# Hand-over from the memory key/value projection to the first feed-forward phase: staging buffers, last transpose, final store waits

A Trainium2 kernel in raw Bass, reviewed for correctness before it was run.

## The reference

~~~python
import math
import jax
import jax.numpy as jnp
from jax import lax
import numpy as np
D_MODEL = 1024
BATCH = 1
SEQ = 1024
DEPTH = 1
DEC_BATCH = 8
DEC_SEQ = 16
PAST_LEN = 1024
CHUNK = 64
A_PAST_CHUNKS = 8
A_BAND = A_PAST_CHUNKS + 1
A_REACH = A_PAST_CHUNKS * CHUNK
N_HEADS_A = 8
HEAD_DIM_A = 64
WIDTH_A = N_HEADS_A * HEAD_DIM_A
REL_CLIP = 128
N_HEADS_B = 4
HEAD_DIM_B = 128
WIDTH_B = N_HEADS_B * HEAD_DIM_B
CONV_W = 4
B_CONV_DIM = 3 * WIDTH_B
N_HEADS_X = 4
HEAD_DIM_X = D_MODEL // N_HEADS_X
N_MEM = 256
D_FF = 2816
EPS = 1e-6
OFF_A = 0
OFF_B = OFF_A + 3 * WIDTH_A
OFF_Z = OFF_B + B_CONV_DIM
OFF_BETA = OFF_Z + WIDTH_B
OFF_DECAY = OFF_BETA + N_HEADS_B
OFF_GATE = OFF_DECAY + N_HEADS_B
N_IN = OFF_GATE + 2 * D_MODEL
kernel_name = 'hybrid_stream_band_attn_gated_delta_step'
def rmsnorm(x, g):
    xf = x.astype(jnp.float32)
    y = xf * lax.rsqrt(jnp.mean(xf * xf, axis=-1, keepdims=True) + EPS)
    return (y * g.astype(jnp.float32)).astype(x.dtype)
def l2norm(x):
    xf = x.astype(jnp.float32)
    return (xf * lax.rsqrt(jnp.sum(xf * xf, axis=-1, keepdims=True) + EPS)).astype(x.dtype)
def swiglu_ffn(x, g, w_gate, w_up, w_down):
    h = rmsnorm(x, g)
    return (jax.nn.silu(h @ w_gate) * (h @ w_up)) @ w_down
def rel_bias(table, d):
    idx = jnp.clip(d, -REL_CLIP, REL_CLIP) + REL_CLIP
    return table[:, idx].astype(jnp.float32)
def band_attention_prompt(q, k, v, table):
    bsz, s, h, dh = q.shape
    nc = s // CHUNK
    pad = ((0, 0), (A_REACH, 0), (0, 0), (0, 0))
    kp = jnp.pad(k, pad)
    vp = jnp.pad(v, pad)
    krel = jnp.arange(A_BAND * CHUNK) - A_REACH
    qrel = jnp.arange(CHUNK)
    bias = rel_bias(table, qrel[:, None] - krel[None, :])
    scale = HEAD_DIM_A ** -0.5
    def one_chunk(c):
        start = c * CHUNK
        qc = lax.dynamic_slice_in_dim(q, start, CHUNK, axis=1)
        kb = lax.dynamic_slice_in_dim(kp, start, A_BAND * CHUNK, axis=1)
        vb = lax.dynamic_slice_in_dim(vp, start, A_BAND * CHUNK, axis=1)
        sc = jnp.einsum('bqhd,bkhd->bhqk', qc, kb).astype(jnp.float32) * scale + bias
        valid = (start + krel) >= 0
        sc = jnp.where(valid[None, None, None, :], sc, -jnp.inf)
        p = jax.nn.softmax(sc, axis=-1).astype(v.dtype)
        return jnp.einsum('bhqk,bkhd->bqhd', p, vb)
    out = lax.map(one_chunk, jnp.arange(nc))
    return out.transpose(1, 0, 2, 3, 4).reshape(bsz, s, h, dh)
def band_attention_sample(q, k_new, v_new, k_cache, v_cache, table):
    t = q.shape[1]
    p_len = k_cache.shape[1]
    kk = jnp.concatenate([k_cache, k_new], axis=1)
    vv = jnp.concatenate([v_cache, v_new], axis=1)
    kpos = jnp.concatenate([jnp.arange(-p_len, 0), jnp.arange(t)])
    bias = rel_bias(table, jnp.arange(t)[:, None] - kpos[None, :])
    sc = jnp.einsum('bqhd,bkhd->bhqk', q, kk).astype(jnp.float32) * (HEAD_DIM_A ** -0.5) + bias
    p = jax.nn.softmax(sc, axis=-1).astype(vv.dtype)
    return jnp.einsum('bhqk,bkhd->bqhd', p, vv)
def causal_conv(x, prev, w):
    t = x.shape[1]
    xp = jnp.concatenate([prev, x], axis=1)
    y = xp[:, 0:t] * w[0]
    for j in range(1, CONV_W):
        y = y + xp[:, j:j + t] * w[j]
    return jax.nn.silu(y), xp[:, -(CONV_W - 1):]
def gated_delta_rule(q, k, v, g, beta, s0, blk):
    bsz, t, h, dk = q.shape
    dv = v.shape[-1]
    n = t // blk
    f32 = jnp.float32
    def blocks(a):
        return a.astype(f32).reshape(bsz, n, blk, h, -1).transpose(1, 0, 3, 2, 4)
    qc, kc, vc = blocks(q), blocks(k), blocks(v)
    gc = jnp.cumsum(blocks(g[..., None])[..., 0], axis=-1)
    bc = blocks(beta[..., None])[..., 0]
    incl = jnp.tril(jnp.ones((blk, blk), bool))
    strict = jnp.tril(jnp.ones((blk, blk), bool), -1)
    decay = jnp.exp(jnp.where(incl, gc[..., :, None] - gc[..., None, :], -jnp.inf))
    kbeta = kc * bc[..., None]
    a_mat = jnp.where(strict, jnp.einsum('nbhid,nbhjd->nbhij', kbeta, kc) * decay, 0.0) + jnp.eye(blk, dtype=f32)
    rhs = jnp.concatenate([vc * bc[..., None], kbeta * jnp.exp(gc)[..., None]], axis=-1)
    sol = lax.linalg.triangular_solve(a_mat, rhs, left_side=True, lower=True, unit_diagonal=True)
    u, w = sol[..., :dv], sol[..., dv:]
    intra = jnp.einsum('nbhid,nbhjd->nbhij', qc, kc) * decay
    qg = qc * jnp.exp(gc)[..., None]
    kdec = kc * jnp.exp(gc[..., -1:] - gc)[..., None]
    glast = jnp.exp(gc[..., -1])
    def step(s, xs):
        u_n, w_n, qg_n, intra_n, kdec_n, gl_n = xs
        v_n = u_n - jnp.einsum('bhlk,bhkv->bhlv', w_n, s)
        o = jnp.einsum('bhlk,bhkv->bhlv', qg_n, s) + jnp.einsum('bhij,bhjv->bhiv', intra_n, v_n)
        s = s * gl_n[..., None, None] + jnp.einsum('bhlk,bhlv->bhkv', kdec_n, v_n)
        return s, o
    s_fin, o = lax.scan(step, s0.astype(f32), (u, w, qg, intra, kdec, glast))
    o = o.transpose(1, 0, 3, 2, 4).reshape(bsz, t, h, dv)
    return o.astype(v.dtype), s_fin.astype(s0.dtype)
def token_mixers(h, lp, a_k_cache, a_v_cache, conv_prev, s0):
    bsz, t, _ = h.shape
    proj = h @ lp['w_in']
    def heads(cols, nh, hd):
        return cols.reshape(bsz, t, nh, hd)
    qa = heads(proj[..., OFF_A:OFF_A + WIDTH_A], N_HEADS_A, HEAD_DIM_A)
    ka = heads(proj[..., OFF_A + WIDTH_A:OFF_A + 2 * WIDTH_A], N_HEADS_A, HEAD_DIM_A)
    va = heads(proj[..., OFF_A + 2 * WIDTH_A:OFF_B], N_HEADS_A, HEAD_DIM_A)
    if a_k_cache is None:
        ya = band_attention_prompt(qa, ka, va, lp['a_rel_bias'])
        keep = min(A_REACH, t)
        new_k, new_v = ka[:, t - keep:], va[:, t - keep:]
    else:
        ya = band_attention_sample(qa, ka, va, a_k_cache, a_v_cache, lp['a_rel_bias'])
        new_k, new_v = ka, va
    xb, new_conv = causal_conv(proj[..., OFF_B:OFF_Z], conv_prev, lp['b_conv_w'])
    qb = l2norm(heads(xb[..., :WIDTH_B], N_HEADS_B, HEAD_DIM_B)) * (HEAD_DIM_B ** -0.5)
    kb = l2norm(heads(xb[..., WIDTH_B:2 * WIDTH_B], N_HEADS_B, HEAD_DIM_B))
    vb = heads(xb[..., 2 * WIDTH_B:], N_HEADS_B, HEAD_DIM_B)
    zb = heads(proj[..., OFF_Z:OFF_BETA], N_HEADS_B, HEAD_DIM_B)
    beta = jax.nn.sigmoid(proj[..., OFF_BETA:OFF_DECAY].astype(jnp.float32))
    decay_in = proj[..., OFF_DECAY:OFF_GATE].astype(jnp.float32) + lp['b_dt_bias'].astype(jnp.float32)
    g = -jnp.exp(lp['b_a_log'].astype(jnp.float32)) * jax.nn.softplus(decay_in)
    ob, new_s = gated_delta_rule(qb, kb, vb, g, beta, s0, min(CHUNK, t))
    ob = rmsnorm(ob, lp['b_out_norm']) * jax.nn.silu(zb)
    gate = jax.nn.sigmoid(proj[..., OFF_GATE:])
    merged = (gate[..., :D_MODEL] * (ya.reshape(bsz, t, WIDTH_A) @ lp['w_branch_a'])
              + gate[..., D_MODEL:] * (ob.reshape(bsz, t, WIDTH_B) @ lp['w_branch_b']))
    return merged @ lp['w_mix_out'], new_k, new_v, new_conv, new_s
def memory_kv(mem, g, wk, wv):
    m = rmsnorm(mem, g)
    bsz = mem.shape[0]
    mk = (m @ wk).reshape(bsz, N_MEM, N_HEADS_X, HEAD_DIM_X)
    mv = (m @ wv).reshape(bsz, N_MEM, N_HEADS_X, HEAD_DIM_X)
    return mk, mv
def cross_attention(x, g, wq, wo, mk, mv):
    bsz, t, _ = x.shape
    q = (rmsnorm(x, g) @ wq).reshape(bsz, t, N_HEADS_X, HEAD_DIM_X)
    sc = jnp.einsum('bqhd,bkhd->bhqk', q, mk).astype(jnp.float32) * (HEAD_DIM_X ** -0.5)
    p = jax.nn.softmax(sc, axis=-1).astype(mv.dtype)
    o = jnp.einsum('bhqk,bkhd->bqhd', p, mv).reshape(bsz, t, D_MODEL)
    return o @ wo
def trunk_layer(x, lp, mem_k, mem_v, a_k_cache, a_v_cache, conv_prev, s0):
    x = x + 0.5 * swiglu_ffn(x, lp['ffn1_norm'], lp['ffn1_w_gate'], lp['ffn1_w_up'], lp['ffn1_w_down'])
    mix, new_k, new_v, new_conv, new_s = token_mixers(rmsnorm(x, lp['mix_norm']), lp, a_k_cache, a_v_cache, conv_prev, s0)
    x = x + mix
    x = x + cross_attention(x, lp['xattn_norm'], lp['xattn_wq'], lp['xattn_wo'], mem_k, mem_v)
    x = x + 0.5 * swiglu_ffn(x, lp['ffn2_norm'], lp['ffn2_w_gate'], lp['ffn2_w_up'], lp['ffn2_w_down'])
    return x, new_k, new_v, new_conv, new_s
def setup_inputs(seed: int = 0) -> dict:
    key = jax.random.key(seed)
    keys = list(jax.random.split(key, 40))
    def nrm(shape, scale=1.0):
        return scale * jax.random.normal(keys.pop(), shape, jnp.float32)
    def gain(shape):
        return 1.0 + nrm(shape, 0.05)
    L = DEPTH
    a_len = min(A_REACH, PAST_LEN)
    dt = jnp.exp(jax.random.uniform(keys.pop(), (L, N_HEADS_B), jnp.float32, math.log(1e-3), math.log(1e-1)))
    a_init = jax.random.uniform(keys.pop(), (L, N_HEADS_B), jnp.float32, 1.0, 16.0)
    return {
        'x_prompt': nrm((BATCH, SEQ, D_MODEL)),
        'x_sample': nrm((DEC_BATCH, DEC_SEQ, D_MODEL)),
        'cache_a_k': nrm((L, DEC_BATCH, a_len, N_HEADS_A, HEAD_DIM_A)),
        'cache_a_v': nrm((L, DEC_BATCH, a_len, N_HEADS_A, HEAD_DIM_A)),
        'state_b_conv': nrm((L, DEC_BATCH, CONV_W - 1, B_CONV_DIM)),
        'state_b_s': nrm((L, DEC_BATCH, N_HEADS_B, HEAD_DIM_B, HEAD_DIM_B), 0.1),
        'cache_mem_k': nrm((L, DEC_BATCH, N_MEM, N_HEADS_X, HEAD_DIM_X)),
        'cache_mem_v': nrm((L, DEC_BATCH, N_MEM, N_HEADS_X, HEAD_DIM_X)),
        'mem_prompt': nrm((BATCH, N_MEM, D_MODEL)),
        'ffn1_norm': gain((L, D_MODEL)),
        'ffn1_w_gate': nrm((L, D_MODEL, D_FF), D_MODEL ** -0.5),
        'ffn1_w_up': nrm((L, D_MODEL, D_FF), D_MODEL ** -0.5),
        'ffn1_w_down': nrm((L, D_FF, D_MODEL), D_FF ** -0.5),
        'mix_norm': gain((L, D_MODEL)),
        'w_in': nrm((L, D_MODEL, N_IN), D_MODEL ** -0.5),
        'a_rel_bias': nrm((L, N_HEADS_A, 2 * REL_CLIP + 1), 0.5),
        'b_conv_w': nrm((L, CONV_W, B_CONV_DIM), CONV_W ** -0.5),
        'b_a_log': jnp.log(a_init),
        'b_dt_bias': dt + jnp.log(-jnp.expm1(-dt)),
        'b_out_norm': gain((L, HEAD_DIM_B)),
        'w_branch_a': nrm((L, WIDTH_A, D_MODEL), WIDTH_A ** -0.5),
        'w_branch_b': nrm((L, WIDTH_B, D_MODEL), WIDTH_B ** -0.5),
        'w_mix_out': nrm((L, D_MODEL, D_MODEL), D_MODEL ** -0.5),
        'xattn_norm': gain((L, D_MODEL)),
        'mem_norm': gain((L, D_MODEL)),
        'xattn_wq': nrm((L, D_MODEL, D_MODEL), D_MODEL ** -0.5),
        'xattn_wk': nrm((L, D_MODEL, D_MODEL), D_MODEL ** -0.5),
        'xattn_wv': nrm((L, D_MODEL, D_MODEL), D_MODEL ** -0.5),
        'xattn_wo': nrm((L, D_MODEL, D_MODEL), D_MODEL ** -0.5),
        'ffn2_norm': gain((L, D_MODEL)),
        'ffn2_w_gate': nrm((L, D_MODEL, D_FF), D_MODEL ** -0.5),
        'ffn2_w_up': nrm((L, D_MODEL, D_FF), D_MODEL ** -0.5),
        'ffn2_w_down': nrm((L, D_FF, D_MODEL), D_FF ** -0.5),
        'final_norm': gain((D_MODEL,)),
    }
def reference(x_prompt, x_sample, cache_a_k, cache_a_v, state_b_conv, state_b_s, cache_mem_k, cache_mem_v,
              mem_prompt, ffn1_norm, ffn1_w_gate, ffn1_w_up, ffn1_w_down, mix_norm, w_in, a_rel_bias,
              b_conv_w, b_a_log, b_dt_bias, b_out_norm, w_branch_a, w_branch_b, w_mix_out, xattn_norm,
              mem_norm, xattn_wq, xattn_wk, xattn_wv, xattn_wo, ffn2_norm, ffn2_w_gate, ffn2_w_up,
              ffn2_w_down, final_norm):
    xp, xs = x_prompt, x_sample
    bp = x_prompt.shape[0]
    p_a_k, p_a_v, p_b_conv, p_b_s, p_mem_k, p_mem_v = [], [], [], [], [], []
    s_a_k, s_a_v, s_b_conv, s_b_s = [], [], [], []
    for l in range(DEPTH):
        lp = {
            'ffn1_norm': ffn1_norm[l], 'ffn1_w_gate': ffn1_w_gate[l], 'ffn1_w_up': ffn1_w_up[l],
            'ffn1_w_down': ffn1_w_down[l], 'mix_norm': mix_norm[l], 'w_in': w_in[l],
            'a_rel_bias': a_rel_bias[l], 'b_conv_w': b_conv_w[l], 'b_a_log': b_a_log[l],
            'b_dt_bias': b_dt_bias[l], 'b_out_norm': b_out_norm[l], 'w_branch_a': w_branch_a[l],
            'w_branch_b': w_branch_b[l], 'w_mix_out': w_mix_out[l], 'xattn_norm': xattn_norm[l],
            'xattn_wq': xattn_wq[l], 'xattn_wo': xattn_wo[l], 'ffn2_norm': ffn2_norm[l],
            'ffn2_w_gate': ffn2_w_gate[l], 'ffn2_w_up': ffn2_w_up[l], 'ffn2_w_down': ffn2_w_down[l],
        }
        mk_p, mv_p = memory_kv(mem_prompt, mem_norm[l], xattn_wk[l], xattn_wv[l])
        conv0 = jnp.zeros((bp, CONV_W - 1, B_CONV_DIM), x_prompt.dtype)
        s_zero = jnp.zeros((bp, N_HEADS_B, HEAD_DIM_B, HEAD_DIM_B), x_prompt.dtype)
        xp, ak, av, cv, sb = trunk_layer(xp, lp, mk_p, mv_p, None, None, conv0, s_zero)
        p_a_k.append(ak)
        p_a_v.append(av)
        p_b_conv.append(cv)
        p_b_s.append(sb)
        p_mem_k.append(mk_p)
        p_mem_v.append(mv_p)
        xs, ak, av, cv, sb = trunk_layer(xs, lp, cache_mem_k[l], cache_mem_v[l], cache_a_k[l], cache_a_v[l],
                                         state_b_conv[l], state_b_s[l])
        s_a_k.append(ak)
        s_a_v.append(av)
        s_b_conv.append(cv)
        s_b_s.append(sb)
    y_prompt = rmsnorm(xp, final_norm)
    y_sample = rmsnorm(xs, final_norm)
    return (y_prompt, y_sample,
            jnp.stack(p_a_k), jnp.stack(p_a_v), jnp.stack(p_b_conv), jnp.stack(p_b_s),
            jnp.stack(p_mem_k), jnp.stack(p_mem_v),
            jnp.stack(s_a_k), jnp.stack(s_a_v), jnp.stack(s_b_conv), jnp.stack(s_b_s))
_drawn_inputs = setup_inputs
def setup_inputs(seed=0):
    import zlib
    import numpy as np
    out = dict(_drawn_inputs(seed))
    spreads = {}
    factors = {'b_out_norm': 3.638, 'xattn_norm': 8.0, 'ffn2_norm': 3.088}
    for name, (base, spread) in spreads.items():
        noise = np.random.default_rng([zlib.crc32(name.encode()), seed]).standard_normal(out[name].shape)
        drawn = base * np.exp(spread * noise) if base else spread * noise
        out[name] = jnp.asarray(drawn.astype(out[name].dtype))
    for name, factor in factors.items():
        out[name] = (out[name] * factor).astype(out[name].dtype)
    return out
~~~

## The kernel before

This version passed the check below.

Parts that the change does not touch are left out, as marked.

~~~python
from contextlib import ExitStack
import numpy as np
import concourse.bass as bass
from concourse import mybir
F32 = mybir.dt.float32
F32R = mybir.dt.float32r
ALU = mybir.AluOpType
ACT = mybir.ActivationFunctionType
AX_X = mybir.AxisListType.X
P = 128
D = 1024
KD = D // P
SEQ = 1024
DB, DS = 8, 16
T = SEQ + DB * DS
NT_TILES = T // P
THIRD = T // 3
FF = 2816
NFF = FF // P
HA, DHA, REACH, REL = 8, 64, 512, 128
HB, DHB, CW = 4, 128, 4
HX, DHX, NMEM = 4, 256, 256
WIN = REACH + P
NBIAS = WIN + P
PADP, PADS = SEQ + CW - 1, DS + CW - 1
PADDED = PADP + DB * PADS
NEG = -1e30
EPS = 1e-6
SBUF_END = 229376
RING = 3
NPS = 4
class Counter:
    def __init__(self, nc, ctx, name):
        self.sem = ctx.enter_context(nc.semaphore(name))
# ... lines 35 to 38 left out
def slot(j, turn):
    return 1 if turn % RING == 1 and j == turn - 1 else j % RING
def sharing(j, turn):
    return [u for u in range(turn) if slot(u, turn) == slot(j, turn)]
# ... lines 43 to 46 left out
def load_units(sp, k, first, turns, turn, at_turn=None, then=None):
    def one(i, j):
        back, last = last_use(j, turn)
        if not (isinstance(i, int) and i < back):
            sp.wait_ge(k.unit_split.sem, k.unit_split.at(turn * i + (last + 1 - turn * back)))
        sp.dma_start(k.w_raw[slot(j, turn)][:, :], k.units[turn * i + (first + j)])\
            .then_inc(k.raw_landed[slot(j, turn)].sem, 16)
    for j in range(turn):
        if j >= k.ahead:
            one(0, j)
        if at_turn and j == 0:
            at_turn(0)
        if then and j == RING - 1:
            then()
    if turns > 1:
# ... lines 62 to 73 left out
def split_units(pool, k, turns, jobs, first=None, left=None):
    turn = len(jobs)
    first = first or jobs
    def one(i, j):
        s, same = slot(j, turn), sharing(j, turn)
        back, last = last_use(j, turn)
        if not (isinstance(i, int) and i < back):
            used = first if isinstance(i, int) else jobs
            pool.wait_ge(k.dense_done.sem, k.dense_done.at(jobs[-1] * i + (used[last] - jobs[-1] * back)))
        elif left:
# ... lines 84 to 98 left out
    if k.split_ahead:
# ... lines 100 to 105 left out
        pool.tensor_tensor(k.w_lo[0][:, :], k.w_raw[0][:, :], k.w_hi[0][:, :].bitcast(F32),
                           ALU.subtract).then_inc(k.unit_split.sem, 1)
def product(pe, out, tiles, n0, n1):
    last = len(tiles) - 1
    for part in range(3):
        for i, (wh, wl, xh, xl) in enumerate(tiles):
            mm = pe.matmul(out, wl if part == 2 else wh, (xl if part == 1 else xh)[:, n0:n1],
                           start=(part == 0 and i == 0), stop=(part == 2 and i == last))
    return mm
def units_done(k, turns, turn):
    for u in range(turn):
        k.raw_landed[slot(u, turn)].base += 16 * turns
    for sig in (k.unit_hi, k.unit_split):
        sig.base += turns * turn
    k.next_unit += turns * turn
    k.phase += 1
# ... lines 122 to 158 left out
class Filler:
    PIECES = 3 * KD
# ... lines 161 to 186 left out
def ffn_phase(nc, k, name, norm, x, xh, xl, work, tail, bias_rows=None, memory=None):
# ... lines 188 to 192 left out
    JOBS = 36
    by_unit = [(u, n) for u in range(4) for n in range(3)]
    by_third = [(u, n) for n in range(3) for u in range(2)] + by_unit[6:]
    LAST = turns - 1
    def order_of(i):
        return by_third if norm and isinstance(i, int) and i == 0 else by_unit
    def sync(sp):
        load_units(sp, k, k.next_unit, turns, 6)
# ... lines 201 to 205 left out
    def tensor(pe):
        def turn(i):
            order = order_of(i)
            for g, (u, n) in enumerate(order):
                if n == 0:
                    pe.wait_ge(k.unit_split.sem, k.unit_split.at(6 * i + (u + 1)))
                if order is by_third and u == 0:
                    norm.wait_split(pe, n)
                if memory and isinstance(i, int) and i == 0:
                    memory.bank_free(pe, g)
                if g < NPS:
                    pe.wait_ge(k.x_added.sem, k.x_added.at(24 * i + (g + 1)))
                else:
                    u0, n0 = order[g - NPS]
                    if u0 % 2 == 0:
                        pe.wait_ge(k.gate_ready.sem, k.gate_ready.at(6 * i + (u0 // 2 * 3 + n0 + 1)))
                    else:
                        pe.wait_ge(k.gate_used.sem, k.gate_used.at(6 * i + (u0 // 2 * 3 + n0 + 1 + 3)))
                tiles = [(k.w_hi[u % RING][:, c * P:(c + 1) * P], k.w_lo[u % RING][:, c * P:(c + 1) * P],
                          xh[:, c, :], xl[:, c, :]) for c in range(KD)]
                mm = product(pe, k.ps[g % NPS][:, 0:THIRD], tiles, n * THIRD, (n + 1) * THIRD)
                mm.then_inc(k.dense_done.sem, 1)
                if order is by_third and g == 1:
                    norm.sums(pe, 2)
                if memory and isinstance(i, int) and i == 0 and g == 1:
                    memory.turn_last(pe)
            g = 12
            pe.wait_ge(k.unit_split.sem, k.unit_split.at(6 * i + 6))
            for n in range(3):
                pe.wait_ge(k.h_ready.sem, k.h_ready.at(6 * i + (3 + n + 1)))
                for d in range(KD):
                    if g >= 12 + NPS:
                        pe.wait_ge(k.x_added.sem, k.x_added.at(24 * i + (g - 12 + 1)))
                    elif g == 12:
                        pe.wait_ge(k.gate_ready.sem, k.gate_ready.at(6 * i + 6))
                    else:
                        pe.wait_ge(k.gate_used.sem, k.gate_used.at(6 * i + (g - 13 + 4 + 3)))
                    tiles = [(k.w_hi[1 + c][:, d * P:(d + 1) * P], k.w_lo[1 + c][:, d * P:(d + 1) * P],
                              h_hi[:, c, :], h_lo[:, c, :]) for c in range(2)]
                    mm = product(pe, k.ps[g % NPS][:, 0:THIRD], tiles, n * THIRD, (n + 1) * THIRD)
                    mm.then_inc(k.dense_done.sem, 1)
                    g += 1
                    if isinstance(i, int) and i == LAST and n >= 1 and d == 4:
                        tail.sums(pe, n - 1)
        if memory:
            memory.norm_split(pe)
        turn(0)
        with pe.Fori(1, LAST) as i:
            turn(i)
        turn(LAST)
    def scalar(act):
# ... lines 257 to 259 left out
                for n in range(3):
                    g = at[2 * c, n]
                    act.wait_ge(k.dense_done.sem, k.dense_done.at(JOBS * i + (g + 1)))
                    act.wait_ge(k.gate_used.sem, k.gate_used.at(6 * i + (3 * c + n + 1)))
                    act.activation(gate[:, n, :], k.ps[g % NPS][:, 0:THIRD], ACT.Silu)\
                        .then_inc(k.gate_ready.sem, 1)
        def third_added(n):
            act.wait_ge(k.x_added.sem, k.x_added.at(24 * LAST + NPS + 8 * (n + 1)))
        if memory:
            memory.norm_split(act)
        if bias_rows:
            bias_rows.load(act)
        if norm:
            norm.square(act, 2)
            norm.root(act, 2)
            norm.upper(act, 2)
        if bias_rows:
            act.wait_ge(k.unit_split.sem, k.unit_split.at(3))
            bias_rows.store(act)
        turn(0)
        with act.Fori(1, turns) as i:
            turn(i)
        if bias_rows:
            bias_rows.stored(act)
        act.preload_act_table_set("natural_log_exp_and_others")
        third_added(0)
        tail.square(act, 0)
        tail.root(act, 0)
        third_added(1)
        tail.square(act, 1)
        if tail.out is None:
            tail.upper(act, 0)
        tail.root(act, 1)
    def vector(dve):
        def turn(i):
            at = {un: g for g, un in enumerate(order_of(i))}
            for c in range(2):
                for n in range(3):
                    g = at[2 * c + 1, n]
                    j = 3 * c + n
                    cols = slice(n * THIRD, (n + 1) * THIRD)
                    dve.wait_ge(k.dense_done.sem, k.dense_done.at(JOBS * i + (g + 1)))
                    dve.wait_ge(k.gate_ready.sem, k.gate_ready.at(6 * i + (j + 1)))
                    up = k.ps[g % NPS][:, 0:THIRD]
                    dve.tensor_tensor(hid[:, j % 2, :], up, gate[:, n, :], ALU.mult).then_inc(k.hid_made.sem, 1)
                    dve.tensor_tensor(h_hi[:, c, cols], up, gate[:, n, :], ALU.mult)\
                        .then_inc(k.gate_used.sem, 1)
                    dve.wait_ge(k.hid_made.sem, k.hid_made.at(6 * i + (j + 1)))
                    dve.wait_ge(k.gate_used.sem, k.gate_used.at(6 * i + (j + 1 + 3)))
# ... lines 309 to 311 left out
            for n in range(3):
                for d in range(KD):
# ... lines 314 to 317 left out
                    g += 1
                    if isinstance(i, int) and i == LAST and 12 + 13 < g <= 12 + 21:
                        tail.scale_chunk(dve, 0, g - 26)
                        if g == 33 and tail.out is None:
                            tail.lower_both(dve, 0)
        if norm:
# ... lines 324 to 336 left out
    k.x_added.base += 24 * turns
    for sig in (k.gate_used, k.gate_ready, k.hid_made, k.h_ready):
        sig.base += 6 * turns
    return stage
class NormSignals:
# ... lines 342 to 347 left out
class Norm:
# ... lines 349 to 382 left out
    def scale(self, dve, n):
        s, b = self.s, n % 2
        if n >= 2 and self.out is None:
            dve.wait_ge(s.nsplit[0].sem, s.nsplit[0].at(n - 1))
            dve.wait_ge(s.nsplit[1].sem, s.nsplit[1].at(n - 1))
# ... lines 388 to 439 left out
    def done(self):
        s, nb = self.s, self.nb
        for sig, n in ((s.nsq, 2), (s.ntotal, 1), (s.nln, 1), (s.nrinv, 1), (s.nscaled, 2)):
            sig.base += n * nb
        if self.out is None:
            for sig, n in ((s.nhi, 2), (s.nsplit[0], 1), (s.nsplit[1], 1)):
                sig.base += n * nb
        else:
            for b in range(2):
# ... lines 449 to 470 left out
class Core:
    def __init__(self, nc, ctx):
# ... lines 473 to 488 left out
        self.psum = ctx.enter_context(nc.psum_tensor("psum", [P, 8, 512], F32))
# ... lines 490 to 512 left out
        self.ya_stored = self.counter("ya_stored", 16)
        self.kv_slot = [self.counter(f"slot_stored{b}", 32) for b in range(2)]
        self.score_read = self.counter("score_read", 2)
        self.merged, self.gated = self.counter("merged", 2), self.counter("gated")
# ... lines 517 to 582 left out
class BiasRows:
# ... lines 584 to 593 left out
    def store(self, act):
        act.wait_ge(self.k.rows_made.sem, self.k.rows_made.at(1))
        act.dma_start(self.k.bias_dram[:, 0:HA * NBIAS], self.rows[:].rearrange("p h m -> p (h m)"))\
            .then_inc(self.k.rows_stored.sem, 16)
    def stored(self, act):
        act.wait_ge(self.k.rows_stored.sem, self.k.rows_stored.at(16))
def attention_phase(nc, k, norm, decay, xh, xl, x, x_to, work):
# ... lines 601 to 617 left out
    PAIRS, ND = HA // 2, 2
    stash = sb("a_stash", [P, 2, PADDED])
    ys = bias_s[:, 0:2 * P]
    TILES = (0, 1, 2, 3, None, 4, 5, 6, 7)
    STEPS, SAMPLE, FULL = len(TILES), TILES.index(None), 4
    filler = Filler(3, 4, [14, 8, 18, 8, 20, 8, 22, 8] + [26, 8] * 5 + [12])
    DONE = 9 + filler.count
# ... lines 625 to 771 left out
    def scalar(act):
        def evacuate(i, g):
# ... lines 774 to 776 left out
            if n == 0:
                act.wait_ge(k.kv_slot[u % 2].sem, k.kv_slot[u % 2].at(32 * i + (16 * (u // 2) + 32)))
            if u == 3:
                act.activation(row[:, n * THIRD:(n + 1) * THIRD], src[:, 0:THIRD], ACT.Copy)\
# ... lines 781 to 789 left out
            if n == 2:
                act.wait_ge(k.evacuated.sem, k.evacuated.at(DONE * i + (g + 1 + ND)))
                act.dma_start(k.proj_dram[4 * i + u], row).then_inc(k.kv_slot[u % 2].sem, 16)
        def load_bias(i):
            act.wait_ge(k.valued.sem, k.valued.at(STEPS * i + 1))
# ... lines 795 to 904 left out
        for b in range(2):
            act.wait_ge(k.kv_slot[b].sem, k.kv_slot[b].at(32 * PAIRS + 32))
    def vector(dve):
        decay.split_weights(dve)
# ... lines 909 to 923 left out
        def pair(i):
            dve.wait_ge(k.evacuated.sem, k.evacuated.at(DONE * i + ((7 if isinstance(i, int) else 3) + ND)))
            for h in range(2):
                hp = slice(64 * h, 64 * h + 64)
# ... lines 928 to 987 left out
MASKS = ("upto", "upto16", "future", "future16", "same16")
# ... lines 989 to 997 left out
PLAN_START, PLAN_NORM, PLAN_GROUP, PLAN_BEFORE, PLAN_LEVEL, PLAN_W, PLAN_STEP, PLAN_LAST = \
    82, 5, 16, 10, 2, 8, 5, 9
FIRST_TAP = 2
class Decay:
    def __init__(self, nc, k):
        NM = 12
# ... lines 1004 to 1122 left out
def delta_phase(nc, k, decay, xh, xl, work):
# ... lines 1124 to 1143 left out
    DT = sb("b_DT", [P, T])
    wT = alias("b_wT", [P, T], at[0] - 4 * T)
    NT = sb("b_NT", [P, T])
    u = alias("b_u", [P, T], at[0] - 4 * T)
    intra = sb("b_intra", [P, T])
    S = sb("b_S", [P, 2, P])
# ... lines 1150 to 1159 left out
    ND = 2
    LV = 18
    START, NORM, GROUP, BEFORE, LEVEL = 0, 1, 7, 10, 11
    W, STEP, END, LAST = LEVEL + LV, LEVEL + LV + 3, LEVEL + LV + 11, LEVEL + LV + 12
# ... lines 1164 to 1313 left out
    def scalar(act):
        def evacuate(i, place):
            evacuate_these(i, filler.finished(place))
        def evacuate_these(i, products):
            for g in products:
                act.wait_ge(k.dense_done.sem, k.dense_done.at(12 * i + (g + 1)))
                b = g % 2
                act.wait_ge(k.kv_slot[b].sem, k.kv_slot[b].at(96 * i + (16 * (g // 2) + 32)))
                act.activation(stash[:, b, :], k.ps[g % ND][:, 0:THIRD], ACT.Copy).then_inc(k.evacuated.sem, 1)
                act.wait_ge(k.evacuated.sem, k.evacuated.at(12 * i + (g + 1 + ND)))
                act.dma_start(k.gate_dram[4 * i + g // 3][:, third(g % 3)], stash[:, b, :])\
                    .then_inc(k.kv_slot[b].sem, 16)
        with act.Fori(0, HB) as i:
            first = filler.finished(START)
# ... lines 1328 to 1416 left out
        for b in range(2):
            act.wait_ge(k.kv_slot[b].sem, k.kv_slot[b].at(96 * HB + 32))
    def vector(dve):
        dve.memset(wz, 0.0)
# ... lines 1421 to 1570 left out
            turn(i, False)
        turn(HB - 1, True)
    stage = Stage(k, sync, gpsimd, tensor, scalar, vector)
    units_done(k, HB, 4)
    for b in range(2):
        k.kv_slot[b].base += 96 * HB
    for c in range(3):
        k.pad_landed[c].base += 16 * HB
    k.z_landed.base += 16 * HB
    for sig, n in ((k.evacuated, 12), (k.dense_done, 12), (k.squared, 9), (k.lned, 9), (k.sq_summed, 9), (k.rooted, 9),
                   (k.per_ready, 1), (k.decayed, 3), (k.scaled, 3), (k.rows_spread, 3), (k.l2_done, 6), (k.grams, 3),
                   (k.kv_turned, 3), (k.y_started, 3), (k.y_turned, 3), (k.x_started, 3), (k.masked_level, LV),
                   (k.p1_ready, LV), (k.p1_done, LV), (k.level_done, LV), (k.corrected, LV), (k.w_ready, 3),
                   (k.u_ready, 3), (k.wu_done, 3), (k.s_ready, 9), (k.ws_done, 9), (k.o_copied, 9), (k.qg_ready, 3),
                   (k.vw_ready, 9), (k.kv_done, 9), (k.o_done, 9), (k.s_loaded, 48), (k.wz_ready, 1), (k.v8_ready, 1),
                   (k.pad_ready, 3), (k.silued, 4), (k.convolved, 3), (k.eg_ready, 3), (k.dt_args, 3), (k.dt_ready, 3),
                   (k.s_final, 1), (k.s_out, 32), (k.conv_loaded, 32), (k.conv_stored, 16), (k.o_scaled, 3), (k.o_normed, 3), (k.yb_stored, 16), (k.tap, 9),
                   (k.nt_made, 3), (k.first_mask, 3), (k.s_decayed, 1)):
        sig.base += n * HB
    return stage
class MemoryEnd:
    def __init__(self, nc, k, norm, work):
        self.k, self.norm = k, norm
        self.kv = nc.alloc_sbuf_tensor_at("m_kv", [P, 2, NMEM], F32, offset=work)
    def norm_split(self, eng):
        for sig in self.norm.s.nsplit:
            eng.wait_ge(sig.sem, sig.at(0))
    def bank_free(self, pe, g):
        k = self.k
        if g < 2:
            pe.wait_ge(k.evacuated.sem, k.evacuated.at(g + 1))
        elif g < 4:
            pe.wait_ge(k.pt_ready.sem, k.pt_ready.at(g - 3))
    def turn_last(self, pe):
        k = self.k
        pe.wait_ge(k.evacuated.sem, k.evacuated.at(2))
        for h in range(2):
            mm = pe.transpose(k.ps[3][:, h * P:(h + 1) * P], self.kv[:, 1, h * P:(h + 1) * P], k.ident[:, :])
        mm.then_inc(k.turned.sem, 1)
def memory_phase(nc, k, own_norm, norm, xh, xl, work, end):
    kv = end.kv
    nat = nc.alloc_sbuf_tensor_at("m_nat", [P, 2, NMEM], F32, offset=work + 8 * NMEM)
    pe_norm = {3: [lambda pe: norm.sums(pe, 0)], 5: [lambda pe: norm.sums(pe, 1)], 7: [lambda pe: norm.sums(pe, 2)]}
    act_norm = {0: [lambda act: norm.square(act, 0)], 1: [lambda act: norm.square(act, 1)],
                2: [lambda act: norm.square(act, 2)], 4: [lambda act: norm.root(act, 0), lambda act: norm.upper(act, 0)],
                6: [lambda act: norm.root(act, 1), lambda act: norm.upper(act, 1)],
                8: [lambda act: norm.root(act, 2), lambda act: norm.upper(act, 2)]}
    UNITS = 2 * KD
    def sync(sp):
        load_units(sp, k, k.next_unit, 1, UNITS)
    def gpsimd(pool):
        for j in range(UNITS):
            s = slot(j, UNITS)
            pool.wait_ge(k.unit_hi.sem, k.unit_hi.at(j + 1))
            if j >= RING:
                pool.wait_ge(k.dense_done.sem, k.dense_done.at(last_use(j, UNITS)[1] + 1))
            pool.tensor_tensor(k.w_lo[s][:, :], k.w_raw[s][:, :], k.w_hi[s][:, :].bitcast(F32), ALU.subtract)\
                .then_inc(k.unit_split.sem, 1)
    def tensor(pe):
        own_norm.tensor(pe)
        for h in range(2):
            pe.wait_ge(own_norm.s.nsplit[h].sem, own_norm.s.nsplit[h].at(1))
        def turn(j):
            pe.wait_ge(k.evacuated.sem, k.evacuated.at(j + 1 + 2))
            for h in range(2):
                mm = pe.transpose(k.ps[2 + j % 2][:, h * P:(h + 1) * P], kv[:, j % 2, h * P:(h + 1) * P],
                                  k.ident[:, :])
            mm.then_inc(k.turned.sem, 1)
        for j in range(UNITS):
            s = slot(j, UNITS)
            pe.wait_ge(k.unit_split.sem, k.unit_split.at(j + 1))
            pe.wait_ge(k.evacuated.sem, k.evacuated.at(j + 1))
            tiles = [(k.w_hi[s][:, c * P:(c + 1) * P], k.w_lo[s][:, c * P:(c + 1) * P], xh[:, c, :], xl[:, c, :])
                     for c in range(KD)]
            product(pe, k.ps[j % 2][:, 0:NMEM], tiles, 0, NMEM).then_inc(k.dense_done.sem, 1)
            if j >= 1:
                turn(j - 1)
            for step in pe_norm.get(j, []):
                step(pe)
    def scalar(act):
        def unit_upper(j):
            s = slot(j, UNITS)
            act.wait_ge(k.raw_landed[s].sem, k.raw_landed[s].at(16 * (sharing(j, UNITS).index(j) + 1)))
            if j >= RING:
                act.wait_ge(k.dense_done.sem, k.dense_done.at(last_use(j, UNITS)[1] + 1))
            act.activation(k.w_hi[s][:, :], k.w_raw[s][:, :], ACT.Copy).then_inc(k.unit_hi.sem, 1)
        own_norm.scalar(act)
        act.wait_ge(k.x_loaded.sem, k.x_loaded.at(16))
        for j in range(2):
            unit_upper(j)
        for j in range(UNITS + 1):
            if j + 2 < UNITS:
                unit_upper(j + 2)
            if j < UNITS:
                act.wait_ge(k.dense_done.sem, k.dense_done.at(j + 1))
                act.wait_ge(k.kv_slot[j % 2].sem, k.kv_slot[j % 2].at(32 * (j // 2) + 32))
                act.activation(kv[:, j % 2, :], k.ps[j % 2][:, 0:NMEM], ACT.Copy).then_inc(k.evacuated.sem, 1)
                act.wait_ge(k.evacuated.sem, k.evacuated.at(j + 1 + 2))
                act.dma_start(k.mem_out[j], kv[:, j % 2, :]).then_inc(k.kv_slot[j % 2].sem, 16)
            if j >= 1:
                act.wait_ge(k.turned.sem, k.turned.at(j))
                act.activation(nat[:, (j - 1) % 2, :], k.ps[2 + (j - 1) % 2][:, 0:NMEM], ACT.Copy)\
                    .then_inc(k.pt_ready.sem, 1)
                act.wait_ge(k.pt_ready.sem, k.pt_ready.at(j))
                act.dma_start(k.mem_turned[j - 1], nat[:, (j - 1) % 2, :]).then_inc(k.kv_slot[(j - 1) % 2].sem, 16)
            for step in act_norm.get(j, []):
                step(act)
        for b in range(2):
            act.wait_ge(k.kv_slot[b].sem, k.kv_slot[b].at(32 * (UNITS // 2) + 32))
    def vector(dve):
        own_norm.vector(dve, both=True)
        dve.wait_ge(k.x_loaded.sem, k.x_loaded.at(16))
        norm.vector(dve, both=True)
    stage = Stage(k, sync, gpsimd, tensor, scalar, vector)
    own_norm.done()
    norm.done()
    units_done(k, 1, UNITS)
    k.x_loaded.base += 16
    n = UNITS
    for sig in (k.dense_done, k.evacuated, k.turned, k.pt_ready):
        sig.base += n
    for b in range(2):
        k.kv_slot[b].base += 16 * n
    return stage
def job_order(units):
    return [(u, n) for n in range(3) for u in range(RING)] + [(u, n) for u in range(RING, units) for n in range(3)]
def used_after(order, per_job):
    return tuple(per_job * (1 + max(j for j, (u, _) in enumerate(order) if u == m)) for m in range(KD))
def load_third(eng, k, st, sources, n):
    if n >= 2:
        eng.wait_ge(k.third_split.sem, k.third_split.at(2 * (n - 1)))
    for c, src in sources:
        eng.dma_start(st[n % 2][:, c:c + 4, :], src[:, :, n * THIRD:(n + 1) * THIRD])\
# ... lines 1704 to 1721 left out
def merge_phase(nc, k, sources, yh, yl, hi, lo, work, stage):
# ... lines 1723 to 1728 left out
    JOBS = len(order)
# ... lines 1730 to 1750 left out
    def scalar(act):
        def load(j):
            m, n = order[j]
            for ab in range(2):
                act.dma_start(gt[:, j % 2, ab, :], k.gate_dram[8 * ab + m][:, n * THIRD:(n + 1) * THIRD])\
                    .then_inc(k.kv_slot[j % 2].sem, 16)
        def gates(j):
            act.wait_ge(k.kv_slot[j % 2].sem, k.kv_slot[j % 2].at(32 * (j // 2) + 32 + 32))
            act.activation(gt[:, j % 2], gt[:, j % 2], ACT.Sigmoid).then_inc(k.gate_sigmoid.sem, 1)
        load(0)
# ... lines 1761 to 1795 left out
    k.dense_done.base += 2 * JOBS
    for sig in (k.merged, k.gated, k.gate_sigmoid, k.merged_hi, k.merged_split):
        sig.base += JOBS
    for b in range(2):
        k.kv_slot[b].base += 16 * JOBS
    return stage
def residual_phase(nc, k, x, xh, xl, tail, sources=None, work=None, x_from=None):
    front = RING if sources else 0
    BACK = KD - RING
    order = [(u, n) for n in range(3) for u in range(front)] + [(u, n) for u in range(front, BACK) for n in range(3)] + \
        [(u, n) for n in range(3) for u in range(BACK, KD)]
    SUMMED = {3 * BACK + RING: 0, 3 * BACK + 2 * RING: 1}
# ... lines 1808 to 1816 left out
    def tensor(pe):
        for j, (m, n) in enumerate(order):
            if n == 0:
                pe.wait_ge(k.unit_split.sem, k.unit_split.at(m + 1))
            if sources and m < RING:
                pe.wait_ge(k.third_split.sem, k.third_split.at(2 * n + 2))
            pe.wait_ge(k.x_added.sem, k.x_added.at(j + 1))
# ... lines 1824 to 1846 left out
    def vector(dve):
# ... lines 1848 to 1850 left out
        for j, (m, n) in enumerate(order):
            if sources and j == RING:
                third_lower(dve, k, st, xh, xl, 2)
            dve.wait_ge(k.dense_done.sem, k.dense_done.at(j + 1))
            if x_from is not None and n == 0:
                dve.wait_ge(k.x_landed[m].sem, k.x_landed[m].at(16))
            xs = x[:, m, n * THIRD:(n + 1) * THIRD]
# ... lines 1858 to 1866 left out
    if x_from is not None:
        for c in range(KD):
            k.x_landed[c].base += 16
    for sig in (k.dense_done, k.x_added):
        sig.base += len(order)
    return stage
def cross_phase(nc, k, norm, xh, xl, room1, room2):
    at = {1: room1, 2: room2}
    def sb(name, room, shape):
        t = nc.alloc_sbuf_tensor_at(name, shape, F32, offset=at[room])
        at[room] += (4 * int(np.prod(shape[1:])) + 31) // 32 * 32
        return t
    q, qn = sb("x_q", 1, [P, 2, T]), sb("x_q_next", 1, [P, 2, T])
    mk, mv = sb("x_mk", 1, [P, 2, NMEM]), sb("x_mv", 1, [P, 2, 2, P])
    qz = sb("x_qz", 1, [P, 2, DB, 32])
    sk = sb("x_sk", 2, [P, 2, DB, NMEM])
    sv = [sb("x_sv0", 1, [P, 4, 2, DHX]), sb("x_sv1", 2, [P, 4, 2, DHX])]
    sc, pt = sb("x_sc", 1, [P, 2, NMEM]), sb("x_pt", 1, [P, 2, 2, P])
    oc = sb("x_o", 2, [P, 2, 2, P])
    nmax, rsum, rinv = (sb(n, 2, [P, 2]) for n in ("x_nmax", "x_rsum", "x_rinv"))
    STEPS = 9
    READ = STEPS + 1
# ... lines 1889 to 1896 left out
    def tensor(pe):
        def scores(i, s):
            pe.wait_ge(k.score_read.sem, k.score_read.at(STEPS * i + (s + 1)))
            o = bank(2, s)
            if s < 8:
                for c in range(2):
                    mm = pe.matmul(o[:, 0:NMEM], q[:, c, s * P:(s + 1) * P], mk[:, c, :], start=(c == 0),
                                   stop=(c == 1))
            else:
# ... lines 1906 to 1979 left out
    def scalar(act):
# ... lines 1981 to 1994 left out
        def turn(i, fill):
# ... lines 1996 to 2006 left out
            def exps(s):
# ... lines 2008 to 2010 left out
                b = s % 2
                act.activation(sc[:, b, :], bank(2, s)[:, 0:NMEM], ACT.Exp, bias=nmax[:, b:b + 1],
                               accum_out=rsum[:, b:b + 1]).then_inc(k.score_read.sem, 1)
            def copy_turned(s):
                act.wait_ge(k.turned.sem, k.turned.at(STEPS * i + (s + 1)))
                if s >= 2:
                    act.wait_ge(k.valued.sem, k.valued.at(STEPS * i + (s - 1 + 1)))
                act.activation(pt[:, s % 2].rearrange("p j c -> p (j c)"), bank(4, s)[:, 0:NMEM], ACT.Copy)\
                    .then_inc(k.pt_ready.sem, 1)
            def copy_o(s):
# ... lines 2021 to 2023 left out
                else:
                    act.wait_ge(k.ys_turned.sem, k.ys_turned.at(i + 1))
                act.wait_ge(k.kv_slot[b].sem, k.kv_slot[b].at(16 * (5 - b) * i + (16 * (s // 2) + 32)))
                if s < 8:
                    act.activation(oc[:, b], bank(6, s)[:, 0:2 * P].rearrange("p (c t) -> p c t", c=2), ACT.Copy)\
# ... lines 2029 to 2037 left out
                act.dma_start(k.o_dram[bass.ds(2 * i, 2), :, s * P:(s + 1) * P].rearrange("c p t -> p c t"), oc[:, b])\
                    .then_inc(k.kv_slot[b].sem, 16)
            def copy_streams():
                act.wait_ge(k.valued.sem, k.valued.at(STEPS * i + 10))
# ... lines 2042 to 2062 left out
        for b in range(2):
            act.wait_ge(k.kv_slot[b].sem, k.kv_slot[b].at(16 * (5 - b) * HX + 32))
    def vector(dve):
        norm.scale(dve, 2)
# ... lines 2067 to 2069 left out
        with dve.Fori(0, HX) as i:
# ... lines 2071 to 2081 left out
            def logits(s):
                dve.wait_ge(k.scored.sem, k.scored.at(STEPS * i + (s + 1)))
                if s >= 2:
                    dve.wait_ge(k.score_read.sem, k.score_read.at(STEPS * i + (s - 1 + 2)))
                dve.tensor_reduce(nmax[:, s % 2:s % 2 + 1], bank(2, s)[:, 0:NMEM], AX_X, ALU.max, negate=True)\
                    .then_inc(k.maxed.sem, 1)
            def normalise(s):
# ... lines 2089 to 2102 left out
    k.qbd_zero.base += 1
    for sig, n in ((k.dense_done, 6), (k.evacuated, 6), (k.scored, STEPS), (k.maxed, STEPS), (k.score_read, STEPS),
                   (k.inverted, STEPS), (k.normed, STEPS), (k.turned, STEPS), (k.pt_ready, STEPS), (k.valued, STEPS),
                   (k.o_read, READ), (k.ys_turned, 1), (k.a_loaded, 32), (k.streams_loaded, 80), (k.qbd_ready, 1), (k.q_moved, 2),
                   (k.kv_slot[0], 80), (k.kv_slot[1], 64)):
        sig.base += n * HX
    return stage
OUTPUTS = {"y_out": (KD, P, T), "a_k_out": (4, P, T), "a_v_out": (4, P, T), "conv_out": (HB, P, 3, (DB + 1) * (CW - 1)),
           "p_s_out": (HB, P, P), "s_s_out": (HB, P, DB, P), "mem_out": (2 * KD, P, NMEM)}
SCRATCH = {"bias_dram": (P, HA * NBIAS + 256), "ya_dram": (4, P, T), "yb_dram": (4, P, T), "x_dram": (KD, P, T),
           "proj_dram": (4 * HB, P, PADDED), "gate_dram": (2 * KD, P, T), "mem_turned": (2 * KD, P, NMEM), "o_dram": (KD, P, T)}
def by_frame(a):
    return a.rearrange("c p t -> p c t")
def hybrid_layer(nc, io):
    with ExitStack() as ctx:
# ... lines 2118 to 2130 left out
        k.bias_dram_flat = k.bias_dram.rearrange("p m -> (p m)")
        big = KD * T * 4
        r1 = k.arena
        r2 = r1 + 2 * big
        def split_pair(name, at):
            return (nc.alloc_sbuf_tensor_at(name + "_hi", [P, KD, T], F32R, offset=at),
                    nc.alloc_sbuf_tensor_at(name + "_lo", [P, KD, T], F32R, offset=at + big))
        xh1, xl1 = split_pair("x1", r1)
        xh2, xl2 = split_pair("x2", r2)
        x_early = nc.alloc_sbuf_tensor_at("x_early", [P, KD, T], F32, offset=r2)
        x_late = nc.alloc_sbuf_tensor_at("x_late", [P, KD, T], F32, offset=r1)
        mem = nc.alloc_sbuf_tensor_at("mem", [P, KD, NMEM], F32, offset=r2 + big)
        mh, ml = (nc.alloc_sbuf_tensor_at(n, [P, KD, NMEM], F32R, offset=r2 + big + 4 * KD * NMEM * (1 + j))
                  for j, n in enumerate(("mem_hi", "mem_lo")))
        def gain(n):
            return k.gains[:, n * KD:(n + 1) * KD]
        with nc.Block() as block:
            @block.sync
            def _(sp):
                for dst, src in ((mem[:], by_frame(k.memt)), (k.gains[:], k.gains_dram), (k.ident[:], k.ident_dram)):
                    sp.dma_start(dst, src).then_inc(k.loaded.sem, 16)
                sp.dma_start(x_early[:], by_frame(k.xt)).then_inc(k.x_loaded.sem, 16)
                sp.wait_ge(k.loaded.sem, k.loaded.at(48))
                for s, n in k.tokens:
                    sp.sem_inc(s.sem, n)
            @block.vector
            def _(dve):
                dve.memset(k.ones[:, :], 1.0)
                dve.memset(k.eps[:, :], EPS)
                dve.memset(k.zero[:, :], 0.0)
        k.loaded.base += 48
        def norm(name, x, n, hi, lo, squares_at, work, rinv_at=None, out=None):
            return Norm(nc, k, k.norm[(int(name[1]) - 1) % 2], name, x, gain(n), hi, lo, work, T, THIRD, squares_at, rinv_at, out)
        work = r2 + big + 12 * KD * NMEM
        n1 = norm("n1", x_early, 0, xh1, xl1, r1, work + 16 * NMEM)
        memory_end = MemoryEnd(nc, k, n1, work)
        memory = memory_phase(nc, k, Norm(nc, k, k.memory_norm, "nm", mem, gain(4), mh, ml, work + 16 * NMEM, NMEM, NMEM,
                                          r2 + big + 4 * KD * NMEM),
                              n1, mh, ml, work, memory_end)
        work = r2 + big
        n2 = norm("n2", x_early, 1, xh1, xl1, r1, work + 23 * T)
        ffn1 = ffn_phase(nc, k, "f1", None, x_early, xh1, xl1, work, n2, BiasRows(nc, k, work + 23 * T), memory_end)
        decay = Decay(nc, k)
        attention = attention_phase(nc, k, n2, decay, xh1, xl1, x_early, k.x_dram, r2)
        delta = delta_phase(nc, k, decay, xh1, xl1, r2)
        merge = merge_phase(nc, k, [(0, by_frame(k.ya_dram)), (4, by_frame(k.yb_dram))], xh1, xl1, xh2, xl2, r2 + 2 * big,
                            (r2, r2 + big))
        work = r1 + big
        n3 = norm("n3", x_late, 2, xh2, xl2, r2, r2 + 2 * big, work)
        mix = residual_phase(nc, k, x_late, xh2, xl2, n3, x_from=k.x_dram)
        cross = cross_phase(nc, k, n3, xh2, xl2, work, r2 + 2 * big)
        o = by_frame(k.o_dram)
        n4 = norm("n4", x_late, 3, xh2, xl2, r2, r2 + 2 * big, work + 24 * T)
        wo = residual_phase(nc, k, x_late, xh2, xl2, n4, sources=[(0, o[:, 0:4]), (4, o[:, 4:8])], work=work)
        n5 = norm("n5", x_late, 5, None, None, r2, r2 + 2 * big, work + 24 * T, out=by_frame(k.y_out))
        ffn2 = ffn_phase(nc, k, "f2", n4, x_late, xh2, xl2, work, n5)
        last = last_norm_phase(nc, k, n5)
        run_stages(nc, memory, ffn1, attention)
        run_stages(nc, delta)
        run_stages(nc, merge)
# ... lines 2191 to 2214 left out
def kernel(**inputs):
# ... lines 2216 to 2224 left out
    arrays = {
# ... lines 2226 to 2240 left out
        "state_s": a["state_b_s"].transpose(1, 2, 0, 3),
        "mem_k": a["cache_mem_k"].reshape(DB, NMEM, HX, 2, P).transpose(2, 4, 3, 0, 1),
        "mem_v": a["cache_mem_v"].reshape(DB, 2, P, HX, DHX).transpose(3, 2, 0, 1, 4),
    }
    arrays = {n: np.ascontiguousarray(v) for n, v in arrays.items()}
    nc = bacc.Bacc("TRN2", target_bir_lowering=False, num_devices=1)
    io = {n: nc.dram_tensor(n, v.shape, F32, kind="ExternalInput").ap() for n, v in arrays.items()}
    for n, shape in OUTPUTS.items():
        io[n] = nc.dram_tensor(n, shape, F32, kind="ExternalOutput").ap()
    for n, shape in SCRATCH.items():
        io[n] = nc.dram_tensor(n, shape, F32, kind="Internal").ap()
# ... lines 2252 to 2259 left out
    conv = r["conv_out"].reshape(HB, P, 3, DB + 1, CW - 1).transpose(3, 4, 2, 0, 1).reshape(DB + 1, CW - 1, -1)
    mk, mv = (r["mem_out"][n * KD:(n + 1) * KD].reshape(D, NMEM).T.reshape(1, 1, NMEM, HX, DHX) for n in range(2))
    keep = min(REACH, SEQ)
    return (yp.reshape(1, SEQ, D), ys.reshape(DB, DS, D),
# ... lines 2264 to 2268 left out
~~~

## The change

The scalar engine used to stop at the end of the memory phase until the last key/value stores had landed, because the staging tiles `m_kv` and `m_nat` lay where the feed-forward phase works. The tiles move to an address that this phase does not use, and the wait for the stores moves to the end of the feed-forward phase's scalar program, beside the wait for the bias rows. The last transpose of the memory phase, which the tensor engine runs inside the feed-forward phase, is issued after the first product instead of the second, so the scalar engine gets it sooner.

~~~diff
--- before.py
+++ after.py
@@ -226,9 +226,9 @@
                 mm = product(pe, k.ps[g % NPS][:, 0:THIRD], tiles, n * THIRD, (n + 1) * THIRD)
                 mm.then_inc(k.dense_done.sem, 1)
                 if order is by_third and g == 1:
                     norm.sums(pe, 2)
-                if memory and isinstance(i, int) and i == 0 and g == 1:
+                if memory and isinstance(i, int) and i == 0 and g == 0:
                     memory.turn_last(pe)
             g = 12
             pe.wait_ge(k.unit_split.sem, k.unit_split.at(6 * i + 6))
             for n in range(3):
@@ -280,8 +280,10 @@
         with act.Fori(1, turns) as i:
             turn(i)
         if bias_rows:
             bias_rows.stored(act)
+        if memory:
+            memory.stored(act)
         act.preload_act_table_set("natural_log_exp_and_others")
         third_added(0)
         tail.square(act, 0)
         tail.root(act, 0)
@@ -1591,8 +1593,9 @@
 class MemoryEnd:
     def __init__(self, nc, k, norm, work):
         self.k, self.norm = k, norm
         self.kv = nc.alloc_sbuf_tensor_at("m_kv", [P, 2, NMEM], F32, offset=work)
+        self.nat = nc.alloc_sbuf_tensor_at("m_nat", [P, 2, NMEM], F32, offset=work + 8 * NMEM)
     def norm_split(self, eng):
         for sig in self.norm.s.nsplit:
             eng.wait_ge(sig.sem, sig.at(0))
     def bank_free(self, pe, g):
@@ -1606,11 +1609,13 @@
         pe.wait_ge(k.evacuated.sem, k.evacuated.at(2))
         for h in range(2):
             mm = pe.transpose(k.ps[3][:, h * P:(h + 1) * P], self.kv[:, 1, h * P:(h + 1) * P], k.ident[:, :])
         mm.then_inc(k.turned.sem, 1)
+    def stored(self, act):
+        for sig in self.k.kv_slot:
+            act.wait_ge(sig.sem, sig.at(32))
 def memory_phase(nc, k, own_norm, norm, xh, xl, work, end):
-    kv = end.kv
-    nat = nc.alloc_sbuf_tensor_at("m_nat", [P, 2, NMEM], F32, offset=work + 8 * NMEM)
+    kv, nat = end.kv, end.nat
     pe_norm = {3: [lambda pe: norm.sums(pe, 0)], 5: [lambda pe: norm.sums(pe, 1)], 7: [lambda pe: norm.sums(pe, 2)]}
     act_norm = {0: [lambda act: norm.square(act, 0)], 1: [lambda act: norm.square(act, 1)],
                 2: [lambda act: norm.square(act, 2)], 4: [lambda act: norm.root(act, 0), lambda act: norm.upper(act, 0)],
                 6: [lambda act: norm.root(act, 1), lambda act: norm.upper(act, 1)],
@@ -1674,10 +1679,8 @@
                 act.wait_ge(k.pt_ready.sem, k.pt_ready.at(j))
                 act.dma_start(k.mem_turned[j - 1], nat[:, (j - 1) % 2, :]).then_inc(k.kv_slot[(j - 1) % 2].sem, 16)
             for step in act_norm.get(j, []):
                 step(act)
-        for b in range(2):
-            act.wait_ge(k.kv_slot[b].sem, k.kv_slot[b].at(32 * (UNITS // 2) + 32))
     def vector(dve):
         own_norm.vector(dve, both=True)
         dve.wait_ge(k.x_loaded.sem, k.x_loaded.at(16))
         norm.vector(dve, both=True)
@@ -2162,9 +2165,9 @@
         def norm(name, x, n, hi, lo, squares_at, work, rinv_at=None, out=None):
             return Norm(nc, k, k.norm[(int(name[1]) - 1) % 2], name, x, gain(n), hi, lo, work, T, THIRD, squares_at, rinv_at, out)
         work = r2 + big + 12 * KD * NMEM
         n1 = norm("n1", x_early, 0, xh1, xl1, r1, work + 16 * NMEM)
-        memory_end = MemoryEnd(nc, k, n1, work)
+        memory_end = MemoryEnd(nc, k, n1, r2 + big + 49 * T)
         memory = memory_phase(nc, k, Norm(nc, k, k.memory_norm, "nm", mem, gain(4), mh, ml, work + 16 * NMEM, NMEM, NMEM,
                                           r2 + big + 4 * KD * NMEM),
                               n1, mh, ml, work, memory_end)
         work = r2 + big
~~~

## The check

The check is the build for the chip, then a run in the instruction-level simulator with its race detector on. The run must end, and the outputs must be finite and agree with the reference within bounds. The ways it can end:

A. it passes
B. a data race: two accesses to the same memory (SBUF, PSUM or DRAM) that nothing orders, a PSUM bank conflict among them
C. a semaphore race: a wait that different increments can meet, or an increment or clear that is not ordered with a wait and can change what the wait sees
D. deadlock or hang: instructions wait on each other for ever, whether the build finds the cycle, the simulator stops, or the run times out
E. NaN or inf turns up in an output or on the way
F. wrong values: finite, but they differ from the reference by more than the check allows
G. a read of memory that was never written or still holds another tile's data, or an access out of bounds
H. the build refuses the kernel: no space, an operand or instruction that the hardware rules do not allow, or a check of the builder such as low-precision accumulation
I. the chip stops the program with an error

## The review, before the run

**New address.** This carries the most risk, because `alloc_sbuf_tensor_at` is given a raw offset. T = 1152 and `big` = 36864 = 32T. `kv` and `nat` take 2048 bytes each, from `r2 + big + 56448` to `+60544`, which is 49T to about 52.6T.
- `mem`, `mh` and `ml` end at 24576.
- n1's scratch starts at 24576 + 4096 = 28672. Its body is hidden. Two scaled thirds (24576) plus two rows of a third (3072) would end it at 56320, just below 56448. The choice of 49T fits that size exactly.
- The feed-forward scratch appears to be `gate` 4T, `hid` 2.67T and two `h` tiles of 8T. That is 22.67T, below the 23T where the next tile starts.
- `BiasRows` starts at 23T. Rows of 8 × 768 floats end at 44.3T. An extra table tile there could reach 49T, but nothing shown allocates one.
- n2's scratch, also from 23T, would end at 47T by the same estimate.
- SBUF has room. The region starts at `r2 + 2*big + 19584`, and n3 and the cross phase already use more than 23680 bytes from `r2 + 2*big`.

**Stores still in flight.** The last kv and nat DMAs may now still be reading when ffn1 begins. Inside ffn1 nothing visible writes 49T to 52.6T.

Attention reuses the space from `r2`, so its first writers to the staging bytes must come after these stores, for which `memory.stored(act)` waits. That wait precedes `tail.square(act, 0)` and `tail.root(act, 0)`. The vector engine's `tail.scale_chunk(dve, 0, ...)` needs that root, and PE's `tail.sums(pe, 0)` needs those squares. Late `x_added` and `dense_done` values therefore imply the stores have landed. The exposed case is a hidden early attention load or Pool memset placed above 47T that waits for neither.

**kv_slot counts.** Each slot starts with 32 tokens and receives 8 kv and 8 nat stores of 16, ending at 288. The old wait was `at(32 * 8 + 32)` with base 0. The new `sig.at(32)` runs in ffn1's stage, after `k.kv_slot[b].base += 16 * n`, so it is 256 + 32 = 288. Attention's first use follows on the same engine with the same base, so no foreign increment can satisfy the wait.

**Reuse inside the memory phase.** Rewriting `kv` at j waits for `32 * (j // 2) + 32`, which covers both earlier stores of that slot. At j = 16 `nat[1]` is rewritten. Its previous store (unit 13) was covered at j = 15 by 256 = 32 + 7·32. Safe.

**turn_last after g = 0.** It waits for `evacuated.at(2)` = 18, which is 2 tokens plus 16 evacuations, so `kv[:, 1]` is complete. It writes `ps[3]`, whose earlier contents (turn 13) the scalar engine copied at j = 14, before evacuation 15. Product g = 0 writes `ps[0]` and needs evacuation 14. Product g = 1 already needed the same value 18. Product g = 3 waits for `pt_ready.at(0)` = 16, so `ps[3]` is not overwritten before it is copied. PSUM accesses from the two engines are on different banks or ordered.

**Deadlock.** At j = 16 the scalar engine waits for `turned` = 16. PE supplies it after g = 0, which needs the first split ffn1 weight, n1's split, evacuation 14 and an `x_added` token. None of these needs the scalar engine beyond j = 15. The new wait at the end of ffn1 depends only on DMAs already issued.

**Old overlap.** `kv[1]` used to lie partly in the bias-row area and is now clear of it. Both readers of `kv[:, 1]`, the store and the transpose, are reads. `mem_turned` appears to be consumed only by the cross phase, well after this wait.

**Numerics and dtypes.** Arithmetic, shapes and dtypes are unchanged. `if memory:` keeps ffn2 out of the new path.

**Least trusted.** The bare constant `49 * T`, against n1's hidden scratch size and attention's hidden early writers.

Chances: A 0.80, B 0.12, C 0.015, D 0.015, E 0.01, F 0.02, G 0.01, H 0.005, I 0.005.

Forecast: A.

## The result

The version passed the check.

## An earlier try

An earlier version of this change failed with a data race:

~~~text
RaceCondition: Single-core race (core 0)
WRITE(n1_rinv_112) without proper synchronization with prior op READ(m_kv_114) that updates slot_stored0 to 112, but this WRITE only waited on slot_stored0 >= 96. The prior op is SDMA packets on HWDGE queue of Activation (qActDynamicHW) engines 0,1,2,3,4,5,6,7,8,9,10,11,12,13,14,15 (#7 on engine 0).
Prior Instruction I-4756 : ACT DMACopy wait:S[evacuated]>=7 out=[dt.float32@mem_out_set+131072:[[256, 128], [1, 256]]] in=[dt.float32@m_kv_114_set:[[512, 128], [1, 256]]] queue=qActDynamicHW mode=Copy oob_is_err=True cce_op=AluOpType.bypass single_packet=False ant_dge_precooked=True  update:S[slot_stored0]+=16
Current Instruction I-4762 : ACT Activation wait:S[norm0_total]>=1 out=[dt.float32@n1_rinv_112_set:[[768, 128], [1, 384]]] in=[dt.float32@psum_set+2048:[[4096, 128], [1, 384]], dt.float32@eps_51_set:[[1, 128], [1, 1]], 0.0009765625, 0] func=ActivationFunctionType.Ln  update:S[norm0_ln]++1
~~~

From that version to this one:

~~~diff
--- before.py
+++ after.py
@@ -2160,19 +2160,19 @@
             def _(dve):
                 dve.memset(k.ones[:, :], 1.0)
                 dve.memset(k.eps[:, :], EPS)
                 dve.memset(k.zero[:, :], 0.0)
         k.loaded.base += 48
         def norm(name, x, n, hi, lo, squares_at, work, rinv_at=None, out=None):
             return Norm(nc, k, k.norm[(int(name[1]) - 1) % 2], name, x, gain(n), hi, lo, work, T, THIRD, squares_at, rinv_at, out)
         work = r2 + big + 12 * KD * NMEM
         n1 = norm("n1", x_early, 0, xh1, xl1, r1, work + 16 * NMEM)
-        memory_end = MemoryEnd(nc, k, n1, r2 + big + 47 * T)
+        memory_end = MemoryEnd(nc, k, n1, r2 + big + 49 * T)
         memory = memory_phase(nc, k, Norm(nc, k, k.memory_norm, "nm", mem, gain(4), mh, ml, work + 16 * NMEM, NMEM, NMEM,
                                           r2 + big + 4 * KD * NMEM),
                               n1, mh, ml, work, memory_end)
         work = r2 + big
         n2 = norm("n2", x_early, 1, xh1, xl1, r1, work + 23 * T)
         ffn1 = ffn_phase(nc, k, "f1", None, x_early, xh1, xl1, work, n2, BiasRows(nc, k, work + 23 * T), memory_end)
         decay = Decay(nc, k)
         attention = attention_phase(nc, k, n2, decay, xh1, xl1, x_early, k.x_dram, r2)
         delta = delta_phase(nc, k, decay, xh1, xl1, r2)
~~~

## Which parts matter

Each of these was run through the same check:

- the change without its part at lines 230 to 230 (from `if memory and isinstance(i, int) and i == 0 and g == 1:`) of the kernel before: passed the check
- the change without its part at lines 1678 to 1679 (from `for b in range(2):`) of the kernel before: passed the check

## Why

**The address decides, and the earlier try shows it.** The earlier version differs in one line: `MemoryEnd` took `r2 + big + 47 * T` in place of `r2 + big + 49 * T`. It failed inside the memory phase, where `n1_rinv_112` was written with nothing ordering it after a store that reads `m_kv_114`.

The message can be counted out to a trip. The store waits for `evacuated` >= 7, which is `j + 1 + 2` at j = 4. Its target offset 131072 is 4 × 128 × 256, which is unit 4 of `mem_out`. Slot 0 starts at 32 and takes kv 0, nat 0, kv 2, nat 2 and kv 4 in that order, so this store raises it to 112. The last wait before it was `32 * (j // 2) + 32` = 96. The same trip then runs `act_norm[4]`, whose first step is `norm.root(act, 0)`, the Ln into `n1_rinv`.

Nothing orders that Ln against the store just issued, in either version. Only distance keeps them apart.

The numbers agree, with `big` = 32T = 36864 and offsets counted from `r2 + big`.
- n1's scratch starts at 28672. Its layout is left out. Two thirds of scaled data (24576 bytes) and a `rinv` of 768 floats (3072 bytes, the width in the message) would put `rinv` at 53248 to 56320.
- At 47T, `m_kv` lies at 54144 to 56192, and its slot 0 meets the first `rinv` row.
- At 49T, `m_kv` starts at 56448, 128 bytes past that estimated end.

By this estimate 48T (55296) would still meet `rinv`; that is not run.

**The store waits.** Each slot counts 32 + 16 × 16 = 288 by the end. The removed wait asked for `32 * (UNITS // 2) + 32` = 288 over a base of 0. The new `sig.at(32)` asks for 256 + 32 = 288 after `k.kv_slot[b].base += 16 * n`. The run that kept the old wait as well also passed, so its removal is neither what makes the version right nor a fault.

The new wait stands before `tail.square(act, 0)` and `tail.root(act, 0)`, so work that depends on the n2 norm comes after the last stores. No run leaves out `memory.stored(act)`, so whether the check needs it is open. A wait computed without the base would be met by the tokens at once; its result is not run.

**The last transpose.** Moving `memory.turn_last(pe)` from g = 1 to g = 0 is also optional: the run with g = 1 passed. At g = 0 it waits for `evacuated` = 18, two tokens and all 16 evacuations, so `kv[:, 1]` is complete.

It writes `ps[3]`. The previous contents, from turn 13, were copied at j = 14, before the evacuation that makes the count 18.

The tensor program puts `turn_last` before `bank_free(pe, 3)`, which waits for `pt_ready` = 16. That count needs the scalar engine's copy at j = 16, which needs `turned` = 16 from `turn_last`. Placing `turn_last` after product 3 would close a cycle; that is not run.

**What stays open.** The runs do not show how much space is free above the staging tiles, the hidden layout of the bias rows, or which early writers of the attention phase come closest to 49T.

## On a chip

The pass says nothing about whether the moved wait saves time on a chip; nothing shown measures it. The Trainium skill, on its page "DMA: Bandwidth & Descriptors", warns that two DMAs in flight on one semaphore can meet a wait before the earlier one has landed. By the code, the `kv_slot` waits in the memory phase and in `stored` each ask for the total of every increment issued so far, so that hazard does not apply there.

## The review in hindsight

The forecast was right. The deciding step was computing n1's end: "Two scaled thirds (24576) plus two rows of a third (3072) would end it at 56320, just below 56448." It also named "The bare constant `49 * T`, against n1's hidden scratch size" as least trusted, and that is where the earlier try at 47T failed.

One step is missing. The paragraph on stores still in flight looks only at ffn1 and attention. The nearer hazard is inside the memory phase: at j = 4 the scalar engine issues a store from `kv[:, 0]` and then runs `norm.root(act, 0)` with no wait on that store between. The shown `act_norm` table gives that order, and it explains why the estimated gap of 128 bytes matters.

The review also left the order of writes after `stored` resting on hidden attention code, and said so.

## What to carry to other kernels

When a staging tile is moved by a raw offset, add up the extent of every tile that lives at the same time, in bytes, including those of the phase the tile came from. Here an offset 2T lower put it on the `rinv` of the n1 norm. An engine that issues a DMA and then computes is not ordered after that DMA by program order, so without a wait distinct addresses may be the only protection. When a wait moves into a later phase, recompute its value from the updated base, and check that every write to those bytes that used to follow the old wait is still ordered after the stores it waited for.
